# A change to a kernel

A Trainium2 kernel in raw Bass. Each change is traced through the code before it is run; then its result is given, and at the end why.

## The inputs

From the reference program:

~~~python
D_MODEL = 1024
BATCH = 1
SEQ = 1024
DEPTH = 1
MIX_WIDTH = D_MODEL
POOL_WIDTH = MIX_WIDTH // 2
SGU_WIDTH = MIX_WIDTH - POOL_WIDTH
POOL_WINDOWS = (2, 4, 8, 16)
POOL_GROUPS = len(POOL_WINDOWS)
POOL_GROUP_DIM = POOL_WIDTH // POOL_GROUPS
SGU_CHUNK = 128
SGU_HEADS = 4
SGU_HEAD_DIM = SGU_WIDTH // SGU_HEADS
IN_PROJ_WIDTH = POOL_WIDTH + 2 * SGU_WIDTH
PEER_HEADS = 8
PEER_N_KEYS = 128
PEER_N_EXPERTS = PEER_N_KEYS * PEER_N_KEYS
PEER_D_KEY = 256
PEER_HALF = PEER_D_KEY // 2
PEER_TOPK = 16
PEER_TOKEN_BLOCK = 128
N_MOD = 6
EPS = 1e-6
kernel_name = "hybrid_pool_sgu_peer_adaln"
_drawn_inputs = setup_inputs
def setup_inputs(seed: int = 0) -> dict:
    key = jax.random.key(seed)
    ks = jax.random.split(key, 20)
    f = jnp.float32
    D = D_MODEL
    L = DEPTH
    nrm = lambda k, shape, s: jax.random.normal(k, shape, f) * s
    return {
        "x": nrm(ks[0], (BATCH, SEQ, D), 1.0),
        "c": nrm(ks[1], (BATCH, D), 1.0),
        "w_ada": nrm(ks[2], (L, D, N_MOD * D), 0.5 * D ** -0.5),
        "b_ada": nrm(ks[3], (L, N_MOD * D), 0.02),
        "g_norm1": 1.0 + nrm(ks[4], (L, D), 0.05),
        "w_in": nrm(ks[5], (L, D, IN_PROJ_WIDTH), D ** -0.5),
        "w_pool": nrm(ks[6], (L, POOL_GROUPS, POOL_GROUP_DIM, POOL_GROUP_DIM), POOL_GROUP_DIM ** -0.5),
        "pool_scale": 1.0 + nrm(ks[7], (L, POOL_WIDTH), 0.1),
        "sgu_ln_g": 1.0 + nrm(ks[8], (L, SGU_WIDTH), 0.05),
        "sgu_ln_b": nrm(ks[9], (L, SGU_WIDTH), 0.02),
        "w_spatial": nrm(ks[10], (L, SGU_HEADS, SGU_CHUNK, SGU_CHUNK), SGU_CHUNK ** -0.5),
        "b_spatial": 1.0 + nrm(ks[11], (L, SGU_HEADS, SGU_CHUNK), 0.05),
        "w_out": nrm(ks[12], (L, MIX_WIDTH, D), MIX_WIDTH ** -0.5),
        "g_norm2": 1.0 + nrm(ks[13], (L, D), 0.05),
        "w_query": nrm(ks[14], (L, D, PEER_HEADS * PEER_D_KEY), D ** -0.5),
        "sub_keys": nrm(ks[15], (L, PEER_HEADS, 2, PEER_N_KEYS, PEER_HALF), PEER_HALF ** -0.5),
        "expert_down": nrm(ks[16], (L, PEER_N_EXPERTS, D), D ** -0.5),
        "expert_up": nrm(ks[17], (L, PEER_N_EXPERTS, D), PEER_HEADS ** -0.5),
        "g_final": 1.0 + nrm(ks[18], (D,), 0.05),
    }
def setup_inputs(seed=0):
    import zlib
    import numpy as np
    out = dict(_drawn_inputs(seed))
    spreads = {}
    factors = {'g_norm1': 2.98,
     'pool_scale': 2.839,
     'sgu_ln_g': 6.421,
     'sgu_ln_b': 27.971,
     'b_spatial': 4.462,
     'g_norm2': 14.271}
    for name, (base, spread) in spreads.items():
        noise = np.random.default_rng([zlib.crc32(name.encode()), seed]).standard_normal(out[name].shape)
        drawn = base * np.exp(spread * noise) if base else spread * noise
        out[name] = __import__('jax').numpy.asarray(drawn.astype(out[name].dtype))
    for name, factor in factors.items():
        out[name] = (out[name] * factor).astype(out[name].dtype)
    return out
~~~

## The kernel

This version passes the check below. Parts that the changes do not touch are left out, as marked.

~~~python
from contextlib import ExitStack
import numpy as np
import concourse.bass as bass
from concourse import mybir
F32 = mybir.dt.float32
U32 = mybir.dt.uint32
ALU = mybir.AluOpType
ACT = mybir.ActivationFunctionType
AX_X = mybir.AxisListType.X
P = 128
D = 1024
SEQ = 1024
TILES = SEQ // P
KC = D // P
HALF = 512
QUADS = 4
QROWS = P // QUADS
QCOLS = D // QUADS
POOL_WINDOWS = (2, 4, 8, 16)
GROUPS = len(POOL_WINDOWS)
HALO = max(POOL_WINDOWS)
IN_WIDTH = 3 * HALF
N_MOD = 6
SHIFT1, SCALE1, GATE1, SHIFT2, SCALE2, GATE2 = range(N_MOD)
HEADS = 8
SIDES = 2 * HEADS
KEYS = 128
TOPK = 16
SLOTS = HEADS * TOPK
EPS = 1e-6
LOWEST = -3.0e38
PAIR = 2
PAIRS = HEADS // PAIR
TURNS = TILES * PAIRS
TURN = PAIR * TOPK
GATHERS = TURN // QUADS
SIDE = KC * P + KEYS
RING_MIX = 6
RING = 8
MIX_TILES = 2
LATE_SLOT = 268
LATE_ORDER = (6, 7, 4, 5, 0, 1, 2, 3)
ADA_STAGE = (0, 1, 0, 1, 0, 0)
ADA_FILL = (1, 1, 2, 2, 3, 4)
ROOT1, FACTOR1, SCALE_H, TURN_H, COPY_H = 0, 1, 2, 3, 4
PROJECT_V, NORM_V, ROOT_V, SCALE_V = 5, 9, 10, 12
PROJECT_A, PROJECT_U, SPATIAL, COPY_A, COPY_U = 9, 13, 14, 13, 21
WINDOWS, MEANS, GATED, POOLED, COPY_Y, PROJECT_OUT, RESIDUAL = 21, 22, 23, 24, 25, 25, 34
MIX_STEPS = RESIDUAL + 1
MIX_HEAD = PROJECT_A
# ... lines 51 to 66 stand in the diff
C_IOTA = C_QUADS + P
C_OWN = C_IOTA + TOPK
C_EPS = C_OWN + QUADS
C_ALL = C_EPS + 1
def shape_constants():
# ... lines 72 to 76 left out
    out[:, C_OWN:C_OWN + QUADS] = s // QROWS == np.arange(QUADS)
# ... lines 78 to 83 left out
class Slot:
    def __init__(self, g, batch, group, column, segment):
        self.g, self.batch, self.group, self.column, self.segment = g, batch, group, column, segment
        self.tile, self.s = g // SLOTS, g % SLOTS
        self.ring = g % RING_MIX if g < LATE_SLOT else LATE_ORDER[g % RING]
        self.fill, self.before = 0, None
        self.first = self.last = self.opens = False
def slot_table():
    table, starts = [], []
    for t in range(TILES):
        for n, turns in enumerate(BATCHES[t]):
            for group in range(QUADS):
                starts.append((len(table), t, group))
                for q in turns:
                    for i in range(GATHERS):
                        x = Slot(len(table), turns, group, (group * PAIRS + q) * GATHERS + i, len(starts) - 1)
                        x.first = n == 0 and group % 2 == 0 and q == turns[0] and i == 0
                        x.last = n == len(BATCHES[t]) - 1 and q == turns[-1] and i == GATHERS - 1
                        x.opens = group == 0 and q == turns[0] and i == 0
                        table.append(x)
    fills, last = [0] * RING, [None] * RING
    for x in table:
        fills[x.ring] += 1
        x.fill, x.before = fills[x.ring], last[x.ring]
        last[x.ring] = x.g
# ... lines 109 to 117 stand in the diff
        if streamed(_e) and (_e or _b < 2):
            LOAD_OF[_e, _b] = len(LOAD_OF)
def wide_bank_uses():
    uses = [(-5, ("turn", 0, 0)), (-4, ("turn", 0, 1)), (-3, ("copy", 0, 0)), (-2, ("copy", 0, 1)), (-1, ("moved", 0))]
    for k in range(1, len(SEGMENTS)):
        uses += [(SEGMENTS[k - 1][0] + 1 + 2 * half, ("copy", k, half)) for half in range(2)]
# ... lines 124 to 130 stand in the diff
        while g in taken or g + 1 in taken:
            g += 1
        taken |= {g, g + 1}
        uses += [(g, ("moved", e))]
    uses.sort()
    return {what: n for n, (_, what) in enumerate(uses)}, {what: g for g, what in uses}
WIDE_USE, WIDE_AT = wide_bank_uses()
def build(nc, x, w_ada, b_ada, columns, w_in, w_pool, pool_scale, w_spatial_t, b_spatial, w_out, g_norm2,
          sides, experts, g_final, constants, first_constants, x1_dram, out):
    with ExitStack() as ctx:
        def sb(name, shape, dt=F32):
            return ctx.enter_context(nc.sbuf_tensor(name, shape, dt))
        def sem(name):
            return ctx.enter_context(nc.semaphore(name))
# ... lines 145 to 157 stand in the diff
        shift2 = sb("shift2", [P, D])
        scale2 = sb("scale2", [P, D])
        gate2 = sb("gate2", [P, QCOLS])
        gf = sb("gf", [P, QCOLS])
        h2_cur = sb("h2_cur", [P, D])
        h2_next = sb("h2_next", [P, D])
        y = h2_next[:, :].rearrange("p (g n) -> p g n", g=QUADS)
        gate1 = h2_next
        h2_t = sb("h2_t", [P, KC, P])
        h2_t_flat = h2_t[:, :, :].rearrange("p k t -> p (k t)")
        pool_scale_row = h2_t_flat[:, 0:HALF]
        x_buf = sb("x_buf", [P, D])
        h_buf = sb("h_buf", [P, D])
        mixed_t = h_buf[:, :].rearrange("p (k t) -> p k t", k=KC)
        h_t_flat = sb("h_t", [P, D])
        h_t = h_t_flat[:, :].rearrange("p (k t) -> p k t", k=KC)
        x1_fin = h_t_flat[:, :].rearrange("p (g n) -> p g n", g=QUADS)
        end = HALO + P
        sums_2_8 = h_t_flat[:, 0:GROUPS * end].rearrange("p (g t) -> p g t", t=end)
        sums_4_16 = h_t_flat[:, GROUPS * end:(2 * GROUPS - 1) * end].rearrange("p (g t) -> p g t", t=end)
# ... lines 178 to 180 left out
        a_t = sb("a_t", [P, GROUPS, end])
        diag = sb("diag", [P, RING, QROWS])
# ... lines 183 to 186 left out
        cand = wide[:, HALF:2 * HALF].rearrange("p (h k) -> p h k", h=PAIR)
        cand2 = wide[:, 2 * HALF:3 * HALF].rearrange("p (h k) -> p h k", h=PAIR)
        score2 = wide[:, 2 * HALF:3 * HALF].rearrange("p (b k) -> p b k", b=4)
        first_factors = wide[:, 2 * HALF:3 * HALF].rearrange("p (g t) -> p g t", g=GROUPS)
        totals = {SHIFT1: wide[:, 0:D], SCALE1: vn_u[:, :], GATE1: gate1[:, :], SHIFT2: shift2[:, :],
# ... lines 192 to 195 left out
        sel_f = sb("sel_f", [P, 2, PAIR, TOPK])
        found = sb("found", [P, 2, PAIR, TOPK])
        best = sb("best", [P, PAIR, TOPK])
# ... lines 199 to 214 left out
        quads = const[:, C_QUADS:C_QUADS + P]
# ... lines 216 to 218 left out
        eps = const[:, C_EPS:C_EPS + 1]
# ... lines 220 to 222 left out
        cols = sb("cols", [P, 5 * KC])
        b_shift1, b_scale1, g1_cols = (cols[:, i * KC:(i + 1) * KC] for i in range(3))
        ln_g, ln_b = cols[:, 3 * KC:3 * KC + GROUPS], cols[:, 3 * KC + GROUPS:4 * KC]
        c_cols = cols[:, 4 * KC:5 * KC]
        shift1 = sb("shift1", [P, KC])
        scale1 = sb("scale1", [P, KC])
        c_act = sb("c_act", [P, KC])
        stat = sb("stat", [P, 24])
# ... lines 231 to 234 left out
        sums = sb("sums", [P, 2, PAIR])
        ps_sum = ctx.enter_context(nc.psum_tensor("ps_sum", [P, QUADS, QCOLS], F32))
        ps_mod = ps_sum[:, :, :].rearrange("p g n -> p (g n)")
        ps_small = ctx.enter_context(nc.psum_tensor("ps_small", [P, HALF], F32))
        ps_s = ps_small[:, P:2 * P]
        ps_mod1 = ps_small[:, 0:2 * KC]
        ps_wide = ctx.enter_context(nc.psum_tensor("ps_wide", [P, HALF], F32))
        ps_m01 = ctx.enter_context(nc.psum_tensor("ps_m01", [P, D], F32))
        ps_m2 = ctx.enter_context(nc.psum_tensor("ps_m2", [P, HALF], F32))
        ps_m3 = ctx.enter_context(nc.psum_tensor("ps_m3", [P, HALF], F32))
        ps_v, ps_a, ps_u, ps_sgu, ps_y = ps_m2, ps_m3, ps_m01[:, 0:HALF], ps_m01[:, HALF:D], ps_m2
        ps_out = [ps_m01[:, 0:HALF], ps_m3[:, :]]
        ps_moved, ps_pair = ps_wide[:, 0:2 * TURN], ps_wide[:, 0:QUADS]
# ... lines 248 to 259 left out
        s_x1n = sem("x1_next_loaded")
        s_x1f = sem("x1_final_loaded")
        s_x1_st = sem("x1_stored")
        s_out = sem("out_stored")
# ... lines 264 to 270 stand in the diff
        s_mod1_ps = sem("mod1_columns_summed")
        s_mod_ps = sem("mod_halves_summed")
        s_mod = sem("mod_halves_ready")
        s_mod1 = sem("mod1_column_steps")
# ... lines 275 to 303 left out
        s_o = sem("out_psum_ready")
# ... lines 305 to 310 left out
        s_wide_ps = sem("wide_bank_filled")
        s_wide_sb = sem("wide_bank_copied")
        s_q = sem("side_query_psum_ready")
        s_q_sb = sem("side_query_ready")
        s_score = sem("side_score_psum_ready")
# ... lines 316 to 320 left out
        s_row = [sem(f"expert_row{r}_landed") for r in range(RING)]
        s_free = sem("ring_slots_used")
        s_dots = sem("dots_ready")
        s_gelu = sem("gelu_ready")
        s_weight = sem("weights_ready")
        s_diag = sem("diags_ready")
        s_scaled = sem("sums_scaled")
        s_added = sem("residual_added")
# ... lines 329 to 334 stand in the diff
        block = ctx.enter_context(nc.Block())
        def quarter(c):
            return slice(c * QROWS, (c + 1) * QROWS)
        def mixer_steps(g):
            return [(t, g - at) for t, at in MIX_AT.items() if 0 <= g - at < MIX_STEPS]
        def side_weights(e, b):
# ... lines 341 to 347 stand in the diff
        @block.sync
        def _(sp):
            sp.dma_start(cols[:, :], columns).then_inc(s_cols, 16)
            def load_ada(m, half):
                if m == GATE1:
                    sp.wait_ge(s_acc, 4 * half + 4)
                elif m > GATE1:
                    sp.wait_ge(s_acc, (m - 2 if m < GATE2 else SCALE2) * KC + 4 * half + 4)
                part = ada_stage[ADA_STAGE[m]][:, 4 * half:4 * half + 4, :]
                sp.dma_start(part, w_ada[m, half]).then_inc(s_ada_w[2 * ADA_STAGE[m] + half], 16)
# ... lines 358 to 364 left out
            def load_side(e, b):
                n = LOAD_OF[e, b]
                if n >= 2:
                    before = [key for key, m in LOAD_OF.items() if m == n - 2][0]
                    sp.wait_ge(s_score, 4 * before[0] + before[1] + 1)
                sp.dma_start(side_buf[n % 2], sides[4 * (e % PAIRS) + b]).then_inc(s_side[n % 2], 16)
            def load_x1_next(t):
                sp.wait_ge(s_x1_st, 16 * (t + 1))
                if t >= 2:
                    sp.wait_ge(s_out, 64 * (t - 1))
# ... lines 375 to 378 left out
            def load_x1_final(t):
                if t == 0:
                    sp.wait_ge(s_pooled, 5)
                elif t == 1:
                    sp.wait_ge(s_pooled, TILES)
                else:
# ... lines 385 to 394 stand in the diff
            load_ada(SHIFT1, 1)
            load_ada(SCALE1, 0)
            load_ada(SCALE1, 1)
            sp.dma_start(w_sp_t[:, :], w_spatial_t).then_inc(s_small, 16)
# ... lines 399 to 408 left out
            for m in (GATE1, SHIFT2, SCALE2):
                sp.dma_start(totals[m][0:1, :], b_ada[m * D:(m + 1) * D].unsqueeze(0)).then_inc(s_b_ada, 16)
# ... lines 411 to 419 left out
            for c in range(QUADS):
                at = GATE2 * D + c * QCOLS
                sp.dma_start(gate2[quarter(c), :], b_ada[at:at + QCOLS].partition_broadcast(QROWS)).then_inc(s_gate2_b, 16)
                sp.dma_start(gf[quarter(c), :],
                             g_final[c * QCOLS:(c + 1) * QCOLS].partition_broadcast(QROWS)).then_inc(s_gf, 16)
            sp.wait_ge(s_acc, (SHIFT2 + 1) * KC)
            for b in range(2):
                load_side(0, b)
            for b in range(2, 4):
                sp.dma_start(ring[FIRST_SIDES[b]][:, 0:SIDE], sides[b]).then_inc(s_side0, 16)
# ... lines 430 to 438 left out
            for g in range(TILES * SLOTS):
                t, s = g // SLOTS, g % SLOTS
                for tile, at in MIX_AT.items():
                    if g == at + RESIDUAL:
# ... lines 443 to 448 stand in the diff
                        load_x1_final(1)
                if g - 4 in SIDE_AT and SIDE_AT[g - 4] in LOAD_OF:
                    n = LOAD_OF[SIDE_AT[g - 4]] + 2
                    if n in follows:
                        load_side(*follows[n])
                if t and s == ADD_SLOT + 1 and t >= MIX_TILES:
                    load_x1_final(t)
                if t and s == NORM_SLOT + END_LATER[t] + 1:
# ... lines 457 to 468 stand in the diff
            for row in (gate1, shift2, scale2):
                nc.gpsimd.memset(row[:, :], 0.0).then_inc(s_zero, 1)
            pool.wait_ge(s_acc, N_MOD * KC)
            for x in TABLE:
                if x.opens:
                    pool.wait_ge(s_placed, x.tile * PAIRS + x.batch[-1] + 1)
                if x.g == LATE_SLOT:
# ... lines 476 to 481 stand in the diff
                    ring[x.ring], None, experts,
                    bass.IndirectOffsetOnAxis(ap=rows_flat[:, x.column:x.column + 1], axis=0),
                ).then_inc(s_row[x.ring], 16)
        @block.tensor
        def _(pe):
            def columns_of(m):
                pe.wait_ge(s_acc, KC * (m + 1))
                for k in range(KC):
                    last = nc.tensor.matmul(ps_mod1[:, m * KC + k:m * KC + k + 1],
                                            totals[m][:, k * P:(k + 1) * P], ones[:, 0:1], start=True, stop=True)
                last.then_inc(s_mod1_ps, 1)
            def mod_rows(m):
                pe.wait_ge(s_acc, KC * (m + 1))
                for n in range(2):
                    part = slice(n * HALF, (n + 1) * HALF)
                    if m > GATE1:
                        pe.wait_ge(s_mod, 2 * (min(m, SCALE2 + 1) - GATE1) - 1 + n)
                    nc.tensor.matmul(ps_mod[:, part], ones, totals[m][:, part], start=True, stop=True).then_inc(s_mod_ps, 1)
            def mixer(n, t):
                if n == TURN_H:
# ... lines 502 to 504 left out
                    for k in range(KC):
# ... lines 506 to 508 left out
                if PROJECT_V <= n < PROJECT_V + 4:
# ... lines 510 to 517 left out
                    if k0 == 0 and t == 5:
                        pe.wait_ge(s_ssq3, QUADS)
                    for k in (k0, k0 + 1):
                        last = nc.tensor.matmul(ps_v[:, :], h_t[:, k, :], w_in_sb[:, 0, k, :],
                                                start=(k == 0), stop=(k == KC - 1))
# ... lines 523 to 544 left out
                if n == SPATIAL:
# ... lines 546 to 548 left out
                    for g in range(GROUPS):
                        part = slice(g * P, (g + 1) * P)
                        last = nc.tensor.matmul(ps_sgu[:, part], vn[:, part], w_sp_t[:, part], start=True, stop=True)
                    last.then_inc(s_sgu, 1)
                if n == POOLED:
# ... lines 554 to 556 left out
                    for g in range(GROUPS):
                        part = slice(g * P, (g + 1) * P)
# ... lines 559 to 561 left out
                if PROJECT_OUT <= n < PROJECT_OUT + 8:
                    part, half, pair = (n - PROJECT_OUT) // 4, (n - PROJECT_OUT) // 2 % 2, (n - PROJECT_OUT) % 2
# ... lines 564 to 574 left out
                    for i in (2 * pair, 2 * pair + 1):
                        k = (1 - part) * GROUPS + i
                        last = nc.tensor.matmul(ps_out[half], mixed_t[:, k, :],
                                                w_out_sb[:, k, half * HALF:(half + 1) * HALF],
                                                start=(part == 0 and i == 0), stop=(part == 1 and i == GROUPS - 1))
                    if n == PROJECT_OUT + 7:
                        last.then_inc(s_o, 1)
            def turn_h2(t, half):
                source, use = h2_next if t else h2_cur, WIDE_USE["turn", t, half]
                pe.wait_ge(s_h2, t + 1)
                if use:
                    pe.wait_ge(s_wide_sb, use)
# ... lines 587 to 590 left out
                last.then_inc(s_wide_ps, 1)
            def spread_h2(k, half):
                start, t, group = SEGMENTS[k]
                source, use = h2_next if t and start % SLOTS == 0 else h2_cur, WIDE_USE["copy", k, half]
                pe.wait_ge(s_h2, t + 1)
                if t and start % SLOTS:
                    pe.wait_ge(s_h2c, t)
                pe.wait_ge(s_wide_sb, use)
                nc.tensor.matmul(ps_wide[:, :], quads[quarter(group), :],
                                 source[quarter(group), half * HALF:(half + 1) * HALF],
                                 start=True, stop=True).then_inc(s_wide_ps, 1)
            def query(e, b, half):
                n = 4 * e + b
                w_q, _ = side_weights(e, b)
                if half == 0:
                    pe.wait_ge(s_wide_sb, WIDE_USE["turn", e // PAIRS, 1] + 1)
                    if n in FIRST_SIDES:
                        pe.wait_ge(s_side0, 32)
# ... lines 609 to 615 stand in the diff
                        pe.wait_ge(s_q_sb, n - 1)
                    elif n == 1:
                        pe.wait_ge(s_x1, 1)
                    else:
                        pe.wait_ge(s_ymix, 1)
                for k in range(4 * half, 4 * half + 4):
                    last = nc.tensor.matmul(ps_query(n), w_q[:, k, :], h2_t[:, k, :],
                                            start=(k == 0), stop=(k == KC - 1))
                if half:
                    last.then_inc(s_q, 1)
            def scores(e, b):
                n = 4 * e + b
                _, keys = side_weights(e, b)
# ... lines 629 to 633 left out
                nc.tensor.matmul(ps_s, q_t[:, n % 2, :], keys, start=True, stop=True).then_inc(s_score, 1)
            def move_choices(e):
                pe.wait_ge(s_route, ROUTE_STEPS * (e + 1))
                pe.wait_ge(s_wide_sb, WIDE_USE["moved", e])
                own = chosen_own[:, :, :].rearrange("p g (e i j) -> p j (g e) i", e=2, j=QUADS)
                for j in range(QUADS):
                    last = nc.tensor.matmul(ps_moved[quarter(j), :], quad_rows, own[:, j, :, :], start=True, stop=True)
                last.then_inc(s_wide_ps, 1)
            def add_expert(x):
                if x.s == 0 and x.tile:
                    pe.wait_ge(s_scaled, x.tile)
                if x.g == 0:
                    pe.wait_ge(s_gate2, 1)
                pe.wait_ge(s_diag, x.g + 1)
                for c in range(QUADS):
                    last = nc.tensor.matmul(ps_sum[quarter(c), x.group, :], diag[:, x.ring, :],
# ... lines 650 to 659 stand in the diff
            pe.wait_ge(s_ones, 1)
            pe.wait_ge(s_const, 16)
            mixer(TURN_H, 0)
            columns_of(SHIFT1)
# ... lines 664 to 699 left out
            for x in TABLE:
# ... lines 701 to 703 left out
                for what, at in WIDE_AT.items():
                    if x.g == at and what[0] == "copy":
                        spread_h2(*what[1:])
                for what, at in WIDE_AT.items():
                    if x.g == at and what[0] == "turn":
                        turn_h2(*what[1:])
                if x.g in SIDE_AT:
                    query(*SIDE_AT[x.g], 0)
                if x.g - 1 in SIDE_AT:
                    query(*SIDE_AT[x.g - 1], 1)
                if x.g - 3 in SIDE_AT:
                    scores(*SIDE_AT[x.g - 3])
                for what, at in WIDE_AT.items():
                    if x.g == at and what[0] == "moved":
# ... lines 718 to 724 stand in the diff
            nc.scalar.activation(c_act[:, :], c_cols, ACT.Silu).then_inc(s_cact, 1)
            act.wait_ge(s_const, 16)
            def mixer(n, t):
                if n == ROOT1:
# ... lines 729 to 733 left out
                    nc.scalar.activation(h_buf[:, :], x_buf[:, :], ACT.Square, accum_out=stat[:, 0:1]).then_inc(s_ssq1, 1)
                    act.wait_ge(s_ssq1, 2 * t + 1)
                    nc.scalar.activation(stat[:, 1:2], stat[:, 0:1], ACT.Sqrt, bias=eps,
                                         scale=1.0 / D).then_inc(s_ssq1, 1)
                if n == SCALE_H:
                    act.wait_ge(s_rms1, t + 1)
                    nc.scalar.mul(h_buf[:, :], x_buf[:, :], stat[:, 2:3]).then_inc(s_h, 1)
                if n in (COPY_H, COPY_H + 1):
# ... lines 742 to 745 left out
                    if t == 5:
                        act.wait_ge(s_added, 1)
                    half = n - COPY_H
                    act.wait_ge(s_tr, 2 * t + half + 1)
                    for k in range(4 * half, 4 * half + 4):
                        last = nc.scalar.activation(h_t[:, k, :], ps_m01[:, k * P:(k + 1) * P], ACT.Identity,
                                                    bias=shift1[:, k:k + 1], scale=scale1[:, k:k + 1])
                    last.then_inc(s_ht, 1)
                if n == ROOT_V:
                    act.wait_ge(s_ln, 3 * t + 2)
                    nc.scalar.activation(stat[:, 6:7], v_mean_var[:, 1:2], ACT.Sqrt, bias=eps).then_inc(s_v_root, 1)
                if n == COPY_A:
# ... lines 758 to 760 left out
                    nc.scalar.copy(a_t[:, :, HALO:end],
# ... lines 762 to 775 left out
            def root2(t):
                act.wait_ge(s_stats2, 3 * (t + 1))
                nc.scalar.activation(stat[:, 4:5], stat[:, 3:4], ACT.Sqrt, bias=eps).then_inc(s_root2, 1)
            def copy_h2_t(t, half):
                if t:
                    act.wait_ge(s_q, 4 * PAIRS * t)
                act.wait_ge(s_wide_ps, WIDE_USE["turn", t, half] + 1)
                nc.scalar.copy(h2_t_flat[:, half * HALF:(half + 1) * HALF], ps_wide[:, :]).then_inc(s_wide_sb, 1)
            def copy_spread(k, half):
                if k >= 2:
                    act.wait_ge(s_dots, SEGMENTS[k - 1][0])
                act.wait_ge(s_wide_ps, WIDE_USE["copy", k, half] + 1)
                nc.scalar.copy(h2_spread[k % 2][:, half * HALF:(half + 1) * HALF], ps_wide[:, :]).then_inc(s_wide_sb, 1)
            def copy_query(e, b):
                n = 4 * e + b
                act.wait_ge(s_q, n + 1)
                if n >= 2:
                    act.wait_ge(s_score, n - 1)
                nc.scalar.copy(q_t[:, n % 2, :], ps_query(n)).then_inc(s_q_sb, 1)
            def copy_score(e, b):
                act.wait_ge(s_score, 4 * e + b + 1)
# ... lines 797 to 802 left out
            def expert_weight(x):
# ... lines 804 to 806 left out
                if x.opens:
                    act.wait_ge(s_wide_sb, WIDE_USE["moved", x.tile * PAIRS + x.batch[-1]] + 1)
                act.wait_ge(s_dots, x.g + 1)
                nc.scalar.activation(act_out[:, s:s + 1], act_in[:, s:s + 1], ACT.Gelu).then_inc(s_gelu, 1)
                act.wait_ge(s_gelu, x.g + 1)
                nc.scalar.mul(weight[:, s:s + 1], gate_flat[:, x.column:x.column + 1],
                              act_out[:, s:s + 1]).then_inc(s_weight, 1)
                act.wait_ge(s_weight, x.g + 1)
# ... lines 815 to 830 stand in the diff
            mixer(COPY_Y, 0)
            copy_mod(SHIFT2)
            root2(0)
            copy_mod(SCALE2)
# ... lines 835 to 853 left out
            for x in TABLE:
# ... lines 855 to 857 left out
                for what, at in WIDE_AT.items():
                    if x.g - 1 == at and what[0] == "copy":
                        copy_spread(*what[1:])
                for what, at in WIDE_AT.items():
                    if x.g - 1 == at and what[0] == "turn":
                        copy_h2_t(*what[1:])
                if x.tile + 1 < TILES and x.s == PREP_AT[x.tile] + ROOT2:
                    root2(x.tile + 1)
                if x.g - 2 in SIDE_AT:
                    copy_query(*SIDE_AT[x.g - 2])
                if x.g - 4 in SIDE_AT:
                    copy_score(*SIDE_AT[x.g - 4])
                if x.g - EXP_SLOT in ROUTE_AT:
                    exp_logits(ROUTE_AT.index(x.g - EXP_SLOT))
                if x.tile and x.s == SQUARE_SLOT + END_LATER[x.tile]:
# ... lines 873 to 880 stand in the diff
            dve.wait_ge(s_cact, 1)
            def sum_ada(m, halves=(0, 1)):
                stage, total, base = ada_stage[ADA_STAGE[m]], totals[m], KC * m
                rows = m in (GATE1, SHIFT2, SCALE2)
                for half in halves:
                    dve.wait_ge(s_ada_w[2 * ADA_STAGE[m] + half], 16 * ADA_FILL[m])
                    for k in range(4 * half, 4 * half + 4):
# ... lines 888 to 894 left out
                        else:
                            if k:
                                dve.wait_ge(s_acc, base + k)
                            step = nc.vector.scalar_tensor_tensor(out=total, in0=stage[:, k, :],
                                                                  scalar=c_act[:, k:k + 1], in1=total,
                                                                  op0=ALU.mult, op1=ALU.add)
                        step.then_inc(s_acc, 1)
            def mod1_columns():
                dve.wait_ge(s_mod1_ps, 2)
                nc.vector.tensor_tensor(shift1[:, :], ps_mod1[:, 0:KC], b_shift1, ALU.add).then_inc(s_mod1, 1)
                nc.vector.tensor_tensor(scale1[:, :], ps_mod1[:, KC:2 * KC], b_scale1, ALU.add).then_inc(s_mod1, 1)
                dve.wait_ge(s_mod1, 2)
                nc.vector.scalar_tensor_tensor(out=scale1[:, :], in0=scale1[:, :], scalar=1.0, in1=g1_cols,
                                               op0=ALU.add, op1=ALU.mult).then_inc(s_mod1, 1)
            def small_weights():
# ... lines 910 to 912 left out
                nc.vector.tensor_tensor(w_sp_v, w_sp_v, tril_t.unsqueeze(1).to_broadcast([P, GROUPS, P]),
# ... lines 914 to 922 left out
            def scale_w_out(n):
                dve.wait_ge(s_o, 1)
                dve.wait_ge(s_mod, 2)
                part = w_out_sb[:, 2 * n:2 * n + 2, :]
# ... lines 927 to 935 left out
            def pool_windows(t):
# ... lines 937 to 943 left out
                nc.vector.tensor_tensor(sums_2_8[:, :, 1:end], a_t[:, :, 1:end], a_t[:, :, 0:end - 1],
                                        ALU.add).then_inc(s_windows, 1)
                dve.wait_ge(s_windows, base + 1)
                nc.vector.tensor_tensor(sums_4_16[:, :, 3:end], sums_2_8[:, 1:GROUPS, 3:end],
                                        sums_2_8[:, 1:GROUPS, 1:end - 2], ALU.add).then_inc(s_windows, 1)
                dve.wait_ge(s_windows, base + 2)
                nc.vector.tensor_tensor(sums_2_8[:, 2:GROUPS, 7:end], sums_4_16[:, 1:GROUPS - 1, 7:end],
                                        sums_4_16[:, 1:GROUPS - 1, 3:end - 4], ALU.add).then_inc(s_windows, 1)
                dve.wait_ge(s_windows, base + 3)
                nc.vector.tensor_tensor(sums_4_16[:, 2:3, 15:end], sums_2_8[:, 3:4, 15:end],
                                        sums_2_8[:, 3:4, 7:end - 8], ALU.add).then_inc(s_windows, 1)
            def pool_means(t):
# ... lines 956 to 973 left out
                if t < TILES - 1:
                    nc.vector.tensor_copy(a_t[:, :, 0:HALO], a_t[:, :, P:end]).then_inc(s_halo, 1)
            def residual(t):
                dve.wait_ge(s_o, t + 1)
                if t == 0:
                    dve.wait_ge(s_mod, 2)
                    for half in range(2):
                        part = slice(half * HALF, (half + 1) * HALF)
# ... lines 982 to 984 left out
                    nc.vector.tensor_tensor(h_buf[:, :], h_buf[:, :], x_buf[:, :], ALU.add).then_inc(s_x1, 1)
                    return
                for half in range(2):
                    part = slice(half * HALF, (half + 1) * HALF)
                    last = nc.vector.tensor_tensor(h_buf[:, part], ps_out[half], x_buf[:, part], ALU.add)
                last.then_inc(s_x1, 1)
            def mixer(n, t):
                if n == FACTOR1:
                    dve.wait_ge(s_ssq1, 2 * (t + 1))
                    nc.vector.reciprocal(stat[:, 2:3], stat[:, 1:2]).then_inc(s_rms1, 1)
# ... lines 995 to 999 left out
                if n == SCALE_V:
                    dve.wait_ge(s_v_root, t + 1)
                    nc.vector.reciprocal(stat[:, 7:8], stat[:, 6:7]).then_inc(s_ln, 1)
# ... lines 1003 to 1013 left out
                if n == GATED:
# ... lines 1015 to 1025 left out
                    nc.vector.tensor_tensor(h_buf[:, HALF:D], h_buf[:, HALF:D], u_t, ALU.mult).then_inc(s_mixed, 1)
                if n == RESIDUAL:
                    residual(t)
            def stats2(t):
# ... lines 1030 to 1040 left out
                nc.vector.scalar_tensor_tensor(out=stat[:, 3:4], in0=h2_mean_var[:, 0:1], scalar=h2_mean_var[:, 0:1],
                                               in1=h2_mean_var[:, 1:2], op0=ALU.mult, op1=ALU.add).then_inc(s_stats2, 1)
            def norm2(t):
                source, target = (h2_next, h2_next) if t else (h_buf, h2_cur)
                dve.wait_ge(s_root2, t + 1)
                nc.vector.reciprocal(stat[:, 5:6], stat[:, 4:5]).then_inc(s_norm2, 1)
# ... lines 1047 to 1050 left out
                nc.vector.tensor_tensor(target[:, :], target[:, :], shift2[:, :], ALU.add).then_inc(s_h2, 1)
            def route_step(n, e):
# ... lines 1053 to 1113 left out
                elif n == 13:
                    for e2, onehot in enumerate((cand, cand2)):
                        last = nc.vector.tensor_reduce(
                            found[:, e2, :, :].rearrange("p h k -> p (h k)"),
                            onehot[:, :, :].rearrange("p h (k a) -> p (h k) a", a=TOPK), AX_X, ALU.add)
                elif n == ROWS_STEP:
                    last = nc.vector.scalar_tensor_tensor(
                        out=chosen[:, 0, :],
                        in0=found[:, 0, :, :].rearrange("p h k -> p (h k)"), scalar=float(KEYS),
                        in1=found[:, 1, :, :].rearrange("p h k -> p (h k)"), op0=ALU.mult, op1=ALU.add)
                elif n == SUM_STEP:
                    dve.wait_ge(s_exp, e + 1)
                    last = nc.vector.tensor_reduce(sums[:, 0, :], exp_v, AX_X, ALU.add)
                elif n == SUM_STEP + 1:
                    last = nc.vector.reciprocal(sums[:, 1, :], sums[:, 0, :])
                elif n == GATE_STEP:
                    last = nc.vector.tensor_tensor(
                        chosen[:, 1, :].rearrange("p (h k) -> p h k", h=PAIR), exp_v,
                        sums[:, 1, :].unsqueeze(2).to_broadcast([P, PAIR, TOPK]), ALU.mult)
                elif n == SPREAD_STEP:
                    both = chosen[:, :, :].rearrange("p e s -> p (e s)")
                    last = nc.vector.tensor_tensor(
                        chosen_own[:, :, :], both.unsqueeze(1).to_broadcast([P, QUADS, 2 * TURN]),
                        own_group.unsqueeze(2).to_broadcast([P, QUADS, 2 * TURN]), ALU.mult)
                last.then_inc(s_route, 1)
            def place_choices(e):
                dve.wait_ge(s_wide_ps, WIDE_USE["moved", e] + 1)
                moved = ps_moved.rearrange("p (g e i) -> p e g i", g=QUADS, e=2)
                columns = slice(e % PAIRS * GATHERS, (e % PAIRS + 1) * GATHERS)
                nc.vector.tensor_copy(expert_rows[:, :, columns], moved[:, 0, :, :]).then_inc(s_placed, 1)
                nc.vector.tensor_copy(gate[:, :, columns], moved[:, 1, :, :]).then_inc(s_wide_sb, 1)
            def dot(x):
                dve.wait_ge(s_row[x.ring], 16 * x.fill)
                if x.g == SEGMENTS[x.segment][0]:
                    dve.wait_ge(s_wide_sb, WIDE_USE["copy", x.segment, 1] + 1)
                down = ring[x.ring][:, 0:D]
                nc.vector.tensor_tensor_reduce(down, down, h2_spread[x.segment % 2], 1.0, 0.0, ALU.mult, ALU.add,
                                               act_in[:, x.g % TURN:x.g % TURN + 1]).then_inc(s_dots, 1)
            def take_h2(t):
                dve.wait_ge(s_h2, t + 1)
# ... lines 1154 to 1178 stand in the diff
            sum_ada(SHIFT1, (0,))
            mixer(FACTOR1, 0)
            sum_ada(SHIFT1, (1,))
            sum_ada(SCALE1)
# ... lines 1183 to 1192 left out
            mixer(RESIDUAL, 0)
# ... lines 1194 to 1197 left out
            nc.vector.scalar_tensor_tensor(out=scale2[:, :], in0=scale2[:, :], scalar=1.0, in1=h2_cur[:, :],
                                           op0=ALU.add, op1=ALU.mult).then_inc(s_gain2, 1)
# ... lines 1200 to 1208 left out
            for x in TABLE:
                dot(x)
                if x.tile and x.s == SCALE_SLOT:
                    scale_sums(x.tile - 1)
                if x.tile and x.s == ADD_SLOT + END_LATER[x.tile]:
                    add_residual2(x.tile - 1)
                if x.tile and x.s == NORM_SLOT + END_LATER[x.tile]:
                    normalize(x.tile - 1)
# ... lines 1217 to 1220 left out
                if x.tile + 1 < TILES and x.s == PREP_AT[x.tile] + STATS2:
                    stats2(x.tile + 1)
                if x.tile + 1 < TILES and x.s == PREP_AT[x.tile] + NORM2:
                    norm2(x.tile + 1)
                for e in range(1, TURNS):
                    n = x.g - ROUTE_AT[e]
                    if 0 <= n < ROUTE_STEPS:
                        route_step(n, e)
                    if x.g - 1 == WIDE_AT["moved", e]:
# ... lines 1230 to 1238 stand in the diff
    from concourse.bass_utils import run_bass_kernel_spmd
    rows = np.ascontiguousarray
    def as_columns(v):
        return np.asarray(v).reshape(-1, P).T
    b_rows = np.asarray(b_ada).reshape(N_MOD, D)
    query_sides = np.transpose(np.asarray(w_query)[0].reshape(KC, P, SIDES, P), (2, 1, 0, 3)).reshape(SIDES, P, KC * P)
    key_sides = np.transpose(np.asarray(sub_keys)[0].reshape(SIDES, KEYS, P), (0, 2, 1))
    arrays = {
        "x": rows(x),
        "w_ada": rows(np.transpose(np.asarray(w_ada)[0].reshape(P, 2, 4, N_MOD, D), (3, 1, 0, 2, 4))),
        "b_ada": rows(b_ada).reshape(-1),
        "columns": rows(np.concatenate([
            as_columns(b_rows[SHIFT1]), as_columns(b_rows[SCALE1]), as_columns(g_norm1), as_columns(sgu_ln_g),
            as_columns(sgu_ln_b), np.asarray(c).reshape(P, KC)], axis=1)),
        "w_in": rows(np.transpose(np.asarray(w_in)[0].reshape(KC, P, 3, HALF)[:, :, [2, 0, 1], :], (2, 1, 0, 3))),
# ... lines 1254 to 1256 left out
        "w_out": rows(np.transpose(np.asarray(w_out)[0].reshape(KC, P, D), (1, 0, 2))),
        "g_norm2": rows(g_norm2).reshape(-1),
        "sides": np.concatenate([query_sides, key_sides], axis=2),
# ... lines 1260 to 1265 left out
    x1_dram = nc.dram_tensor("x1_scratch", (TILES, P, D), F32).ap()
    out = nc.dram_tensor("out", (1, SEQ, D), F32, kind="ExternalOutput").ap()
# ... lines 1268 to 1270 left out
~~~

## The check

Each version is built for the chip and then run in the instruction-level simulator with its race detector on. The run must end, and the outputs must be finite and agree with the reference within bounds. A version can fail by a data race, a semaphore race, a deadlock, NaN or inf, wrong values, a read of memory that it has not written, or a refusal by the build. The simulator fills memory that was never written with NaN and refuses most reads of bytes that still belong to an earlier tile.

## Change 1, to the kernel above

~~~diff
--- before.py
+++ after.py
@@ -51,16 +51,22 @@
 MIX_AT = {1: -MIX_HEAD, 2: 31, 3: 70, 4: 109, 5: 150, 6: 190, 7: 230}
 SCALE_W_SLOTS = (3, 6, 9, 12)
 STATS2, ROOT2, NORM2, TURN_H2, COPY_H2 = 0, 1, 2, 3, 4
-PREP_AT = [45, 36] + [24] * (TILES - 2)
+PREP_AT = [45, 36, 28] + [24] * (TILES - 3)
 SCALE_SLOT, ADD_SLOT, SQUARE_SLOT, PAIR_SUM_SLOT, ROOT_SLOT, NORM_SLOT = 0, 3, 5, 7, 9, 11
 END_LATER = [0, 10] + [0] * (TILES - 2)
+SPLIT_SLOT = SLOTS * TILES - PAIR * PAIR * GATHERS
+SPLIT_SCALE, SPLIT_ADD, SPLIT_SQUARE, SPLIT_PAIR, SPLIT_ROOT, SPLIT_NORM = 1, 3, 5, 7, 9, 11
+ENDS = [(t, 0, QUADS) for t in range(TILES - 1)] + [(TILES - 1, 0, 2), (TILES - 1, 2, QUADS)]
 ROWS_STEP, SUM_STEP, GATE_STEP, SPREAD_STEP = 14, 15, 17, 18
 ROUTE_STEPS = 19
 EXP_SLOT, MOVE_SLOT = 11, 19
 SIDES_BEFORE = (20, 15, 10, 5)
+SIDES_CLOSE = (17, 13, 9, 5)
 ROUTE_AT = [None, 2, 28, 50, 74, 98]
 for _t in range(1, TILES):
     ROUTE_AT += [SLOTS * _t + s for s in (2, 28, 68, 94)][:2 if _t == TILES - 1 else 4]
+HELD_FROM = 11
+ROUTE_AT[HELD_FROM] = 289
 BATCHES = [((0,), (1,), (2,), (3,))] + [((0, 1), (2, 3))] * (TILES - 1)
 C_IDENT = 0
 C_QUADS = C_IDENT + P
@@ -109,9 +115,11 @@
     return table, starts
 TABLE, SEGMENTS = slot_table()
 FIRST_SIDES = {2: 4, 3: 5}
-SIDE_AT = {(ROUTE_AT[e] - SIDES_BEFORE[b]): (e, b) for e in range(2, TURNS) for b in range(4)}
+SIDE_AT = {(ROUTE_AT[e] - (SIDES_CLOSE if e == HELD_FROM else SIDES_BEFORE)[b]): (e, b)
+           for e in range(2, TURNS) for b in range(4)}
+assert len(SIDE_AT) == 4 * (TURNS - 2)
 def streamed(e):
-    return e // PAIRS <= MIX_TILES or e % PAIRS == 0
+    return e < HELD_FROM
 LOAD_OF = {}
 for _e in range(TURNS):
     for _b in range(4):
@@ -124,7 +132,7 @@
     for t in range(1, TILES):
         uses += [(SLOTS * (t - 1) + PREP_AT[t - 1] + TURN_H2 + 2 * half, ("turn", t, half)) for half in range(2)]
         uses += [(SLOTS * t + PAIR_SUM_SLOT + END_LATER[t], ("pair", t - 1))]
-    uses += [(SLOTS * TILES, ("pair", TILES - 1))]
+    uses += [(SPLIT_SLOT + SPLIT_PAIR, ("pair", TILES - 1)), (SLOTS * TILES, ("pair", TILES))]
     taken = {g + i for g, _ in uses for i in range(2)}
     for e in range(1, TURNS):
         g = ROUTE_AT[e] + MOVE_SLOT
@@ -145,13 +153,12 @@
         weights = sb("weights", [P, KC * (IN_WIDTH + D)])
         w_in_sb = weights[:, 0:KC * IN_WIDTH].rearrange("p (b k n) -> p b k n", b=3, k=KC)
         w_out_sb = weights[:, KC * IN_WIDTH:].rearrange("p (k n) -> p k n", k=KC)
-        held = [weights[:, n * SIDE:(n + 1) * SIDE] for n in range(4 * (PAIRS - 1))]
-        late = weights[:, KC * (IN_WIDTH + D) - (RING - RING_MIX) * 2 * D:]
+        held = [weights[:, n * SIDE:(n + 1) * SIDE] for n in range(SIDES)]
         work = sb("work", [P, RING_MIX * 2 * D + 2 * SIDE + 2 * D])
         ada_stage = [work[:, i * KC * D:(i + 1) * KC * D].rearrange("p (k n) -> p k n", k=KC) for i in range(2)]
         ring = [work[:, r * 2 * D:(r + 1) * 2 * D] for r in range(RING_MIX)]
-        ring += [late[:, (r - RING_MIX) * 2 * D:(r - RING_MIX + 1) * 2 * D] for r in range(RING_MIX, RING)]
         at_sides = RING_MIX * 2 * D
+        ring += [weights[:, SIDES * SIDE:SIDES * SIDE + 2 * D], work[:, at_sides:at_sides + 2 * D]]
         side_buf = [work[:, at_sides + i * SIDE:at_sides + (i + 1) * SIDE] for i in range(2)]
         at_spread = at_sides + 2 * SIDE
         h2_spread = [work[:, at_spread + i * D:at_spread + (i + 1) * D] for i in range(2)]
@@ -264,7 +271,7 @@
         s_side = [sem(f"side_buffer{i}_loaded") for i in range(2)]
         s_side0 = sem("first_sides_in_ring_loaded")
         s_zero = sem("rows_cleared")
-        s_held = sem("sides_held")
+        s_held = [sem("first_three_turns_sides_held"), sem("last_turns_sides_held")]
         s_cact = sem("c_act_ready")
         s_ones = sem("ones_ready")
         s_acc = sem("ada_sum_steps")
@@ -329,6 +336,7 @@
         s_ssq3 = sem("final_squares_ready")
         s_rms3 = sem("final_factor_ready")
         s_final = sem("y_ready")
+        s_spare = sem("spare_root_taken")
         x_v = x.rearrange("b (t p) d -> (b t) p d", p=P)
         out_v = out.rearrange("b (t g k) (c n) -> (b t) c k g n", g=QUADS, k=QROWS, c=QUADS)
         x1_rows = x1_dram.rearrange("t (g k) (c n) -> t c k g n", g=QUADS, c=QUADS)
@@ -341,7 +349,7 @@
             if (e, b) in LOAD_OF:
                 buf = side_buf[LOAD_OF[e, b] % 2]
             else:
-                buf = held[4 * (e % PAIRS - 1) + b] if e else ring[FIRST_SIDES[b]]
+                buf = held[4 * (e % PAIRS) + b] if e else ring[FIRST_SIDES[b]]
             return buf[:, 0:KC * P].rearrange("p (k n) -> p k n", k=KC), buf[:, KC * P:SIDE]
         def ps_query(n):
             return (ps_m2, ps_m3)[n % 2][:, 0:P] if n < 4 else ps_small[:, 0:P]
@@ -385,10 +393,11 @@
                     sp.wait_ge(s_added, t)
                 for c in range(QUADS):
                     sp.dma_start(x1_fin[quarter(c), :, :], x1_rows[t, c]).then_inc(s_x1f, 16)
-            def store_out(t):
-                sp.wait_ge(s_final, t + 1)
+            def store_out(n):
+                t, first, end = ENDS[n]
+                sp.wait_ge(s_final, n + 1)
                 for c in range(QUADS):
-                    sp.dma_start(out_v[t, c], y[quarter(c), :, :]).then_inc(s_out, 16)
+                    sp.dma_start(out_v[t, c][:, first:end, :], y[quarter(c), first:end, :]).then_inc(s_out, 16)
             sp.dma_start(const[:, :], constants).then_inc(s_const, 16)
             load_x(0)
             load_ada(SHIFT1, 0)
@@ -443,6 +452,11 @@
                         store_x1(tile)
                         if tile + 1 < TILES:
                             load_x(tile + 1)
+                    if tile == TILES - 1 and g == at + RESIDUAL:
+                        sp.wait_ge(s_o, TILES)
+                        for q in (PAIRS - 1, 0, 1, 2):
+                            for n in range(4 * q, 4 * q + 4):
+                                sp.dma_start(held[n], sides[n]).then_inc(s_held[q == PAIRS - 1], 16)
                     if tile == 4 and g == at + MEANS + 1:
                         load_x1_final(0)
                     if tile == TILES - 1 and g == at + POOLED + 1:
@@ -457,12 +471,10 @@
                     store_out(t - 1)
                 if t + 1 < TILES and s == PREP_AT[t] - 8:
                     load_x1_next(t + 1)
-                if g == LATE_SLOT + 1:
-                    sp.wait_ge(s_o, TILES)
-                    for n in range(4 * (PAIRS - 1)):
-                        sp.dma_start(held[n], sides[4 + n]).then_inc(s_held, 16)
-            store_out(TILES - 1)
-            sp.wait_ge(s_out, 64 * TILES)
+                if g == SPLIT_SLOT + SPLIT_NORM + 1:
+                    store_out(TILES - 1)
+            store_out(TILES)
+            sp.wait_ge(s_out, 64 * (TILES + 1))
         @block.gpsimd
         def _(pool):
             nc.gpsimd.memset(a_t[:, :, 0:HALO], 0.0).then_inc(s_halo0, 1)
@@ -476,6 +488,8 @@
                     pool.wait_ge(s_o, TILES)
                 if x.before is not None:
                     pool.wait_ge(s_free, x.before + 1)
+                elif x.ring == RING - 1:
+                    pool.wait_ge(s_score, 4 * HELD_FROM)
                 elif x.ring in FIRST_SIDES.values():
                     pool.wait_ge(s_score, 4)
                 nc.gpsimd.indirect_dma_start(
@@ -609,7 +623,8 @@
                     elif streamed(e):
                         pe.wait_ge(s_side[LOAD_OF[e, b] % 2], 16 * (LOAD_OF[e, b] // 2 + 1))
                     else:
-                        pe.wait_ge(s_held, 16 * 4 * (PAIRS - 1))
+                        last_turn = e % PAIRS == PAIRS - 1
+                        pe.wait_ge(s_held[last_turn], 16 * 4 * (1 if last_turn else PAIRS - 1))
                     if n >= 4:
                         pe.wait_ge(s_score_sb, n)
                     elif n >= 2:
@@ -650,10 +665,12 @@
                                             ring[x.ring][:, D + c * QCOLS:D + (c + 1) * QCOLS],
                                             start=x.first, stop=x.last, skip_group_check=True)
                 last.then_inc(s_free, 1)
-            def pair_sum(t):
-                pe.wait_ge(s_ssq3, QUADS * (t + 1))
-                pe.wait_ge(s_wide_sb, WIDE_USE["pair", t])
-                nc.tensor.matmul(ps_pair, quads, stat[:, 8:12], start=True, stop=True).then_inc(s_wide_ps, 1)
+            def pair_sum(n):
+                t, first, end = ENDS[n]
+                pe.wait_ge(s_ssq3, QUADS * t + end)
+                pe.wait_ge(s_wide_sb, WIDE_USE["pair", n])
+                nc.tensor.matmul(ps_pair[:, first:end], quads, stat[:, 8 + first:8 + end],
+                                 start=True, stop=True).then_inc(s_wide_ps, 1)
             def side(e, b):
                 query(e, b, 0)
                 query(e, b, 1)
@@ -718,7 +735,9 @@
                         move_choices(what[1])
                 if x.tile and x.s == PAIR_SUM_SLOT + END_LATER[x.tile]:
                     pair_sum(x.tile - 1)
-            pair_sum(TILES - 1)
+                if x.g == SPLIT_SLOT + SPLIT_PAIR:
+                    pair_sum(TILES - 1)
+            pair_sum(TILES)
         @block.scalar
         def _(act):
             act.wait_ge(s_cols, 16)
@@ -815,16 +834,19 @@
                 if x.before is not None:
                     act.wait_ge(s_free, x.before + 1)
                 nc.scalar.mul(diag[:, x.ring, :], quad_rows, weight[:, s:s + 1]).then_inc(s_diag, 1)
-            def square3(t):
-                act.wait_ge(s_added, t + 1)
-                for g in range(QUADS):
+            def square3(n):
+                t, first, end = ENDS[n]
+                act.wait_ge(s_added, n + 1)
+                for g in range(first, end):
                     if t or g:
                         act.wait_ge(s_ssq3, QUADS * t + g)
                     nc.scalar.activation(ps_m2[:, 0:QCOLS], y[:, g, :], ACT.Square,
                                          accum_out=stat[:, 8 + g:9 + g]).then_inc(s_ssq3, 1)
-            def root3(t):
-                act.wait_ge(s_wide_ps, WIDE_USE["pair", t] + 1)
-                nc.scalar.activation(stat[:, 12:16], ps_pair, ACT.Sqrt, bias=eps, scale=1.0 / D).then_inc(s_wide_sb, 1)
+            def root3(n):
+                _, first, end = ENDS[n]
+                act.wait_ge(s_wide_ps, WIDE_USE["pair", n] + 1)
+                nc.scalar.activation(stat[:, 12 + first:12 + end], ps_pair[:, first:end], ACT.Sqrt, bias=eps,
+                                     scale=1.0 / D).then_inc(s_wide_sb, 1)
             for n in range(COPY_Y):
                 mixer(n, 0)
             copy_mod(GATE1)
@@ -873,8 +895,14 @@
                     square3(x.tile - 1)
                 if x.tile and x.s == ROOT_SLOT + END_LATER[x.tile]:
                     root3(x.tile - 1)
-            square3(TILES - 1)
-            root3(TILES - 1)
+                if x.g == SPLIT_SLOT + SPLIT_SQUARE:
+                    square3(TILES - 1)
+                if x.g == SPLIT_SLOT + SPLIT_ROOT:
+                    root3(TILES - 1)
+            act.wait_ge(s_ssq3, QUADS * (TILES - 1) + 2)
+            nc.scalar.activation(stat[:, 20:21], eps, ACT.Sqrt, bias=eps).then_inc(s_spare, 1)
+            square3(TILES)
+            root3(TILES)
         @block.vector
         def _(dve):
             nc.vector.memset(ones, 1.0).then_inc(s_ones, 1)
@@ -1154,25 +1182,30 @@
                 dve.wait_ge(s_wide_ps, max(WIDE_USE["copy", k, 1] + 1 for k in range(len(SEGMENTS))
                                            if SEGMENTS[k][0] <= t * SLOTS))
                 nc.vector.tensor_copy(h2_cur[:, :], h2_next[:, :]).then_inc(s_h2c, 1)
-            def scale_sums(t):
-                dve.wait_ge(s_free, SLOTS * (t + 1))
+            def scale_sums(n):
+                t, first, end = ENDS[n]
+                dve.wait_ge(s_free, SLOTS * (t + 1) if end == QUADS else SPLIT_SLOT)
                 if t + 1 < TILES:
                     dve.wait_ge(s_h2c, t + 1)
-                elif t:
+                else:
                     dve.wait_ge(s_out, 64 * t)
-                nc.vector.tensor_tensor(y, ps_sum[:, :, :], gate2[:, :].unsqueeze(1).to_broadcast([P, QUADS, QCOLS]),
+                nc.vector.tensor_tensor(y[:, first:end, :], ps_sum[:, first:end, :],
+                                        gate2[:, :].unsqueeze(1).to_broadcast([P, end - first, QCOLS]),
                                         ALU.mult).then_inc(s_scaled, 1)
-            def add_residual2(t):
-                dve.wait_ge(s_scaled, t + 1)
+            def add_residual2(n):
+                t, first, end = ENDS[n]
+                dve.wait_ge(s_scaled, n + 1)
                 dve.wait_ge(s_x1f, 64 * (t + 1))
-                nc.vector.tensor_tensor(y, y, x1_fin, ALU.add).then_inc(s_added, 1)
-            def normalize(t):
-                dve.wait_ge(s_wide_sb, WIDE_USE["pair", t] + 1)
-                nc.vector.reciprocal(stat[:, 16:20], stat[:, 12:16]).then_inc(s_rms3, 1)
-                dve.wait_ge(s_rms3, t + 1)
-                if t == 0:
+                part = y[:, first:end, :]
+                nc.vector.tensor_tensor(part, part, x1_fin[:, first:end, :], ALU.add).then_inc(s_added, 1)
+            def normalize(n):
+                _, first, end = ENDS[n]
+                dve.wait_ge(s_wide_sb, WIDE_USE["pair", n] + 1)
+                nc.vector.reciprocal(stat[:, 16 + first:16 + end], stat[:, 12 + first:12 + end]).then_inc(s_rms3, 1)
+                dve.wait_ge(s_rms3, n + 1)
+                if n == 0:
                     dve.wait_ge(s_gf, 64)
-                for g in range(QUADS):
+                for g in range(first, end):
                     last = nc.vector.scalar_tensor_tensor(out=y[:, g, :], in0=y[:, g, :], scalar=stat[:, 16 + g:17 + g],
                                                           in1=gf[:, :], op0=ALU.mult, op1=ALU.mult)
                 last.then_inc(s_final, 1)
@@ -1230,9 +1263,15 @@
                         place_choices(e)
                 if x.tile + 1 < TILES and x.s == SLOTS - 1:
                     take_h2(x.tile + 1)
-            scale_sums(TILES - 1)
-            add_residual2(TILES - 1)
-            normalize(TILES - 1)
+                if x.g == SPLIT_SLOT + SPLIT_SCALE:
+                    scale_sums(TILES - 1)
+                if x.g == SPLIT_SLOT + SPLIT_ADD:
+                    add_residual2(TILES - 1)
+                if x.g == SPLIT_SLOT + SPLIT_NORM:
+                    normalize(TILES - 1)
+            scale_sums(TILES)
+            add_residual2(TILES)
+            normalize(TILES)
 def kernel(x, c, w_ada, b_ada, g_norm1, w_in, w_pool, pool_scale, sgu_ln_g, sgu_ln_b, w_spatial, b_spatial,
            w_out, g_norm2, w_query, sub_keys, expert_down, expert_up, g_final):
     import concourse.bacc as bacc
~~~

### Trace

1. The diff, in order.
 - Constants: `PREP_AT` tile 2 moves to 28; `SPLIT_SLOT` = 1024 − 2·2·8 = 992; `ENDS` has 9 entries (tile 7 in groups 0-1, then 2-3); `SIDES_CLOSE`; `ROUTE_AT[11]` = 289.
 - `SIDE_AT` and `streamed(e)`: turns below 11 are streamed.
 - `wide_bank_uses`: a new pair use at 999, and ("pair", 8) at 1024.
 - SBUF: `held` has 16 sides in `weights`; ring 6 follows them, ring 7 lies over `side_buf`.
 - `s_held` becomes two semaphores; `s_spare` is new.
 - sync: held loads move to tile 7's RESIDUAL; `store_out` is split.
 - gpsimd: ring 7's first fill waits `s_score` ≥ 44.
 - tensor: held waits, `pair_sum`. scalar: `square3`, `root3`, a spare Sqrt. vector: split end steps.

2. Space. `weights` is 8·(1536+1024) = 20480 floats. SIDE = 1024+128 = 1152; 16·1152 = 18432; ring 6 takes 2048 and ends at 20480 exactly. `work` from `at_sides` holds 2304 floats of sides, and ring 7 takes 2048 of them, short of `h2_spread`. This fits.

3. Which turns use `held`? e ≥ 11: e = 11 has e%4 = 3 (held 12..15), e = 12..14 use held 0..11, and so on. `sides[n]` is indexed 4·(e%4)+b, as in `load_side`. The loop loads q = 3 into `s_held[1]` (4·16 = 64), and q = 0,1,2 into `s_held[0]` (192). The waits are 16·4·1 = 64 and 16·4·3 = 192. Each equals the full total, so it admits no partial meeting.

4. When do the held loads issue? Tile 7's RESIDUAL is g = 230+34 = 264, after `s_o` ≥ 8, so every w_in and w_out matmul has finished. Does `s_o` reach 8 from mixers alone? One increment per tile at PROJECT_OUT+7 gives 8; `scale_w_out` only waits on it. The ring 6 slice overlaps only w_out's tail, and its first fill at g ≥ 268 follows `if x.g == LATE_SLOT:` with `pool.wait_ge(s_o, TILES)`. That closes it.

5. Ring 7 against `side_buf`. LATE_ORDER = (6,7,4,5,0,1,2,3), g%8 = 4 at 268 gives ring 0; 269→1, 270→2, 271→3, 272→6, 273→7. So the first ring-7 fill is g = 273, waiting `s_score` ≥ 44, i.e. all scores of e = 0..10. Those are the last readers of the side buffers, given e ≥ 11 uses `held`. Is 44 reached in time, or does a cycle form? Turn 10 is tile 2's third: `ROUTE_AT[10]` = 256+68 = 324? `ROUTE_AT` is [None,2,28,50,74,98], indices 0..5, which would leave tile 1 beginning at index 6.

6. Correction of that index: tile t's loop adds s = 2,28,68,94 at 128t. Index 6 = 130, 7 = 156, 8 = 196, 9 = 222, 10 = 258, 11 = 284, 12 = 324, 13 = 350. So `ROUTE_AT[11]` moves 284→289. Scores of e = 10, b = 3 come at g = 258−5+3 = 256, and sides at 238, 243, 248, 253. PE reaches 256 before needing slot 273, and pool waits only on earlier work. Does PE's add_expert at 256 lag the gather? Gathers up to 272 do not depend on ring 7. No cycle from there.

7. Side times for e = 11: 289−(17,13,9,5) = 272, 276, 280, 284. For e = 12: 324−20 = 304. For e = 10 the last is 253. No collision, and `assert len(SIDE_AT) == 4 * (TURNS - 2)` has 4·(32−2)... TURNS = 8·4 = 32, giving 120. Length of `ROUTE_AT`: 6+6·4+2 = 32, turns 0..31. Query halves at g, g+1, score at g+3, copy at g+2 and g+4; with spacing 4, the next query at g+4 waits `s_score_sb` ≥ n, the copy of the previous score. PE at x.g = 276 waits on act's `copy_score` at g = 276 in its loop. Act at 276 first needs its earlier slots' work. Can act's slot 276 be reached before PE's 276 finishes?

8. Act's order within a slot places copies before or after `expert_weight` in left-out lines; it starts each slot with `s_dots` ≥ g+1, which needs the gather of g, and, at slot 276, `s_free` of slot g−8. PE completes `add_expert` up to 275 or so. Before 276, act depends on earlier PE slots only. Existing spacing was 5; with 4 the copy (iteration g+4) and next query (iteration g+4) are in one iteration. DVE's 276 dot needs no PE at 276. If `expert_weight` precedes the copies in act, it waits on `s_free` of slot 268, already past. No cycle.

9. Sides vs route: route of 11 starts at 289 and the last score copy is at 284+4 = 288. Turn 11 steps run 289..307, while e = 10's run 258..276: no overlap. e = 12 starts at 324. Side copies of e = 11 touch `scores` buffers from 276 on, as in the former spacing (280−... ) : before, sides of e = 11 began at 264, earlier than now, so hazards against e = 10's route reads only relax. exp at ROUTE+11 = 300 and moved at ≥ 308. Batch 1 of tile 2 consumes turns (2,3), opening at tile 2... batch n = turns (2,3) of tile 2 opens at 256+64 = 320. `place_choices(11)` lands on slot at `WIDE_AT`+1. Uses near 308: the walk `while g in taken or g + 1 in taken` may push it by copies at SEGMENTS[k−1][0]+1, +3.

10. Segments in tile 2 are 16 slots: starts 256, 272, 288, 304, 320. Copies at start+1 and +3 of the preceding segment: 305,306 and 307,308 taken. `g = ROUTE_AT+MOVE` = 308 taken; 309,310 free? Tile 3 "turn" uses: 256+`PREP_AT[2]`+3 = 256+28+3 = 287, +2 = 289; taken 287-290. Pair at 256+7 = 263. But copies at 289,290 (288+1) and 291,292 collide with turn half 1 at 289!

11. Does the collision matter? Two uses with g = 289: `uses.sort()` orders ("copy",...) before ("turn",...). With halves: copy half 0 at 289, copy half 1 at 291; turns at 287 and 289. So uses: turn0 287, copy0 289, turn1 289, copy1 291. The PE loop issues copies before turns, and act too (`copy` loop, then `turn` loop). Numbering thus matches issue order. Previously PREP 24 gave 283, 285, without tie, but tile 1 (36): 128+36+3 = 167, copies at 161,163 and 177. Tile 0 starts: batches of single turns, 8 slots per segment; 45+3 = 48, 50 versus 41,43,49,51. No tie there, though turn 48 and copy 49 interleave. The tie closes by order. Moved 11: at 309 if 309,310 untaken; next copy 321. Yes. placed at DVE 310, before 320.

12. `h2_t` overwrite: `copy_h2_t(3, ·)` waits `s_q` ≥ 4·4·3 = 48, all queries of e ≤ 11, whose last is at slot 284, n = 47, with half 1 at 285. Turn 0 at PE 287, copy at act 288. Closed; at 24 it would have been 284, so the 28 follows the delay. PE's query (12) waits turn use. Norm2 at 256+28+2 = 286, root2 285, stats2 284; `load_x1_next(3)` at 256+28−8 = 276, waiting `s_x1_st` for tile 3. `turn_h2` at PE 287 waits `s_h2` 4 from DVE slot 286. The overwriting of `h2_next` by load: for t ≥ 2, `s_out`≥64(t−1) in the shown line; unchanged. `h2_next` at tile 2 is read by spread only for a segment starting on a tile. Fine.

13. Does `h2_next` load wait on act's sub-slot? store_out(t−1) is issued before at NORM+1, unchanged for t = 2. sync's order at g: held loads at 264 now precede store_out(1) at 268 and x1 loads at 276. `s_o` 8 arrives from PE at 230+25+7 = 262. `store_x1(7)` at 264 already waits the same point. No cycle.

14. Load follows: `follows` is left out, driven by LOAD_OF with n−2 prior. LOAD_OF now: e = 0 b 0,1; e = 1..10 all: 42 loads. Loads of turns previously held start at 12; now fewer or more: earlier `e//4 <= 2 or e%4 == 0` included e ≤ 11 and later. All after 11 vanish. The parity waits `16*(n//2+1)` hold.

15. Tile 7 halves. Slots 896..1023; batch two (turns 2,3) covers 960..1023, group segments 960, 976, 992, 1008. At g = 992 groups 0 and 1 are complete: `s_free` ≥ 992. But PSUM: `ps_sum[P,4,256]` fp32, groups 0-1 in bank 0 and 2-3 in bank 1. From 992 on, PE writes bank 1 while DVE reads bank 0. Different banks; closed. Hang check: DVE after dot(993) waits `s_free` ≥ 992, needing diag of 991 from act, needing dots of 991. Fine.

16. `y` is `h2_next`: at tile 7 nothing loads after; `dve.wait_ge(s_out, 64*7)` secures store 6. Is `h2_next` still read by spread? At t = 7, segment 896 reads `h2_next`, and store 6's own scale_sums at slot 896 waits `s_h2c` 7. Fine. `x1_fin` load 7 waits `s_added` ≥ 7 and `s_x1f` 512; issued at 896+4.

17. `square3(7)`: `s_added` ≥ 8 then groups 0,1, each waiting `s_ssq3` 28, 29. `square3(8)`: s_added 9; waits 30, 31. It writes `ps_m2[:, 0:256]`: mixers and queries no longer use that bank. `pair_sum(7)`: `s_ssq3` ≥ 30, `pair_sum(8)` 32. `ps_pair` columns 0:2 then 2:4 share ps_wide; the second waits WIDE_USE prior copied. Uses at 999: is a copy or moved at 999? Copies at 977, 979 for the last segment; 993 would be next but segment 1008's copies come at 992+1 = 993, 995. Taken 999,1000 fresh. Moved 31 is early. PE waits use count = index, matching the chain.

18. Counts `s_scaled` 9, `s_final` 9, `s_rms3` 9: the per-n waits n+1 fit. Store counts: 9·64 = 576 = 64·(TILES+1). Is the wait `s_scaled` ≥ x.tile in add_expert ≤ 7? Yes. The DMA slice `out_v[t,c]` is (k,g,n), sliced 0:2 on g; y matches.

19. Spare Sqrt: writes `stat[:,20:21]`, reads `eps`. stat has 24 columns; use of 20 elsewhere could lie in left-out lines 231-234 (`v_mean_var`, `h2_mean_var` views perhaps). Those belong to mixers and preparation, long finished by then; s_ssq3 ≥ 30 is met by act's own work. Its purpose is a table reload.

20. Second `scale_sums(8)` reads bank 1 after `s_free` 1024; `y` groups 2-3 while store 7 reads groups 0-1: disjoint columns. `normalize(8)` reads `stat[:,14:16]`, written by `root3(8)`. The `s_out` wait of 448 can it be met by store 7's increments? Store 7 issues only after its own scale step, which passed at 448. Closed.

21. Forecast: the riskiest accesses are ring 7 over `side_buf`, closed by `pool.wait_ge(s_score, 4 * HELD_FROM)`, and the tie at 289, closed by the copy-before-turn order on both queues. A left-out `follows` line remains a small doubt. Nothing found fails.

Verdict before the run: it passes the check (chance of passing: 80 in 100).

### Result

The version passed the check. It also gave the right result on a Trainium2 chip.

## Why change 1 passed

A near version deadlocked:

~~~text
DeadlockException: Deadlock detected!
simulate(): machine quiescent with 18 timeline(s) still parked — deadlock:
  core 0 I-1458: parked on SemWait { wait: SyncWait { sync_type: semaphore, id: 189, ant_name: Some("ring_slots_used"), wait_mode: sem_ge_imm, wait_value: Some(274), wait_reg: None }, receive_overhead_ns: 8 }
  core 0 I-15842: parked on SemWait { wait: SyncWait { sync_type: semaphore, id: 171, ant_name: Some("wide_bank_filled"), wait_mode: sem_ge_imm, wait_value: Some(71), wait_reg: None }, receive_overhead_ns: 8 }
[cut]
~~~

From that version to this one:

~~~diff
--- before.py
+++ after.py
@@ -453,4 +453,9 @@
                         if tile + 1 < TILES:
                             load_x(tile + 1)
+                    if tile == TILES - 1 and g == at + RESIDUAL:
+                        sp.wait_ge(s_o, TILES)
+                        for q in (PAIRS - 1, 0, 1, 2):
+                            for n in range(4 * q, 4 * q + 4):
+                                sp.dma_start(held[n], sides[n]).then_inc(s_held[q == PAIRS - 1], 16)
                     if tile == 4 and g == at + MEANS + 1:
                         load_x1_final(0)
@@ -467,9 +472,4 @@
                 if t + 1 < TILES and s == PREP_AT[t] - 8:
                     load_x1_next(t + 1)
-                    if tile == TILES - 1 and g == at + RESIDUAL:
-                        sp.wait_ge(s_o, TILES)
-                        for q in (PAIRS - 1, 0, 1, 2):
-                            for n in range(4 * q, 4 * q + 4):
-                                sp.dma_start(held[n], sides[n]).then_inc(s_held[q == PAIRS - 1], 16)
                 if g == SPLIT_SLOT + SPLIT_NORM + 1:
                     store_out(TILES - 1)
~~~

The likeliest place to break was the load of the weights that stay in SBUF. Turn 11 is the first turn not streamed. Its first query, at slot 272, waits for `s_held[1]` to reach 64. The printed block issues those loads at g = 230 + 34 = 264, directly under `for tile, at in MIX_AT.items()`, after `sp.wait_ge(s_o, TILES)`. That wait also protects `w_in` and `w_out`, which the loads overwrite.

The near version put the block inside `if t + 1 < TILES and s == PREP_AT[t] - 8:`. There `tile` and `at` are left at 7 and 230, so g must be 264, where s = 8. In tile 2 the outer test needs s = 20 (g = 276). Both tests never hold together, so no load is issued and `s_held` stays 0.

The message fits. `wide_bank_filled` 71 is `copy_spread(26, 0)`, use number 70, whose matmul the PE issues at slot 273. `ring_slots_used` 274 waits for slot 273's release, which ring 7 needs before slot 281. The PE therefore most likely stopped at slot 272; the cut message does not print its own wait.

The rule comes from the code: an increment that is waited for must be issued on a path that executes.

The trace in hindsight. Steps 3, 4 and 13 decided it: totals 64 and 192 match the waits, and the loads issue at 264 after `s_o` reaches 8. Step 21 named ring 7 and the tie at 289 as riskiest, not this load.

Step 14 is false: "Loads of turns previously held start at 12". Turn 12 was streamed, since 12 % 4 == 0; the first held turn was 13. Turn 11's loads vanish as well. Step 16 is wrong on one wait: the printed `load_x1_final(7)` waits only for `s_added`; it is `add_residual2` that waits for `s_x1f` to reach 512. Step 17 first gives the copies at 977 and 979 to the last segment; they belong to the segment that starts at 992, and those of the last one are at 993 and 995, as the step then says.

Step 13 leaned on the unprinted body of `store_x1`, step 8 on the unprinted order in act's loop, step 14 on `follows`, and step 19 on a guess about the views of `stat`. The pass settles these for the simulator, and the chip's result was right.

To carry over. When a block that issues loads is moved in a slot loop, work out the slots at which every enclosing condition holds together, including loop variables left over from a finished inner loop, and check that a later wait's increments are really issued.
